# A change to a kernel

A Trainium2 kernel in Tile. Each change is traced through the code before it is run; then its result is given, and at the end why.

## The inputs

From the reference program:

~~~python
D_MODEL = 1024
BATCH = 1
SEQ = 1024
DEPTH = 1
D_MIX = D_MODEL
W_A = D_MIX // 2
HA_HEAD_DIM = 128
HA_HEADS = W_A // HA_HEAD_DIM
W_B = D_MIX - W_A
HB_HEAD_DIM = 64
HB_HEADS = W_B // HB_HEAD_DIM
HGRN_CHUNK = 64
DECAY_LORA = max(32, int(round(1.8 * W_B ** 0.5 / 32)) * 32)
AAA_LORA = max(32, int(round(1.8 * W_B ** 0.5 / 32)) * 32)
GATE_LORA = max(32, int(round(0.6 * W_B ** 0.8 / 32)) * 32)
N_HGRN_COLS = 4 * W_A
N_RWKV_COLS = 3 * W_B + DECAY_LORA + AAA_LORA + GATE_LORA
D_IN_PROJ = N_HGRN_COLS + N_RWKV_COLS
D_FF = ((8 * D_MODEL // 3 + 255) // 256) * 256
NORM_EPS = 1e-6
RWKV_GN_EPS = 64e-5
L2_EPS = 1e-12
kernel_name = 'hybrid_hgrn2_rwkv7_macaron'
_first_inputs = setup_inputs
~~~

The reference program's inputs, by name, type and shape:

~~~text
x: float32 [1, 1024, 1024]
ffn1_norm: float32 [1, 1024]
ffn1_w_gate: float32 [1, 1024, 2816]
ffn1_w_up: float32 [1, 1024, 2816]
ffn1_w_down: float32 [1, 2816, 1024]
mix_norm: float32 [1, 1024]
w_in: float32 [1, 1024, 3744]
hgrn_lb_logits: float32 [2, 512]
hgrn_out_norm: float32 [1, 512]
rwkv_shift_mu: float32 [1, 1696]
rwkv_w0: float32 [1, 512]
rwkv_w2: float32 [1, 32, 512]
rwkv_a0: float32 [1, 512]
rwkv_a2: float32 [1, 32, 512]
rwkv_g2: float32 [1, 96, 512]
rwkv_k_k: float32 [1, 512]
rwkv_k_a: float32 [1, 512]
rwkv_r_k: float32 [1, 8, 64]
rwkv_gn_w: float32 [1, 512]
rwkv_gn_b: float32 [1, 512]
w_out: float32 [1, 1024, 1024]
ffn2_norm: float32 [1, 1024]
ffn2_w_gate: float32 [1, 1024, 2816]
ffn2_w_up: float32 [1, 1024, 2816]
ffn2_w_down: float32 [1, 2816, 1024]
final_norm: float32 [1024]
~~~

## The kernel

This version passes the check below.

~~~python
import math
from contextlib import ExitStack
from types import SimpleNamespace
import concourse.bass as bass
import concourse.tile as tile
from concourse import mybir
from concourse._compat import with_exitstack
F32 = mybir.dt.float32
F32R = mybir.dt.float32r
U8 = mybir.dt.uint8
AF = mybir.ActivationFunctionType
ALU = mybir.AluOpType
P = 128
D = 1024
KD = 8
T = 1024
TB = 512
NB = T // TB
NF = 22
GROUPS = ((0, 4), (4, 4), (8, 4), (12, 4), (16, 3), (19, 3))
EPS = 1e-6
GN_EPS = 64e-5
C = 64
H = C // 2
NC = TB // C
CW = math.exp(-0.5)
NLOW = 64
NG = 96
AHEAD = 6000
RMS_AT = 4
SOON = 20000
COLS = {}
_n = 0
for _name, _w in (("n1", 8), ("nm", 8), ("n2", 8), ("nf", 8), ("lg", 8), ("onorm", 4), ("mu", 14),
                  ("w0", 4), ("a0", 4), ("k_k", 4), ("k_a", 4), ("r_k", 4), ("gn_w", 4), ("gn_b", 4)):
    COLS[_name] = (_n, _n + _w)
    _n += _w
NCOL = _n
def f32(ap):
    return ap.bitcast(F32)
class Half:
    def __init__(self, hi, lo):
        self.hi, self.lo = hi, lo
    def __getitem__(self, idx):
        return Half(self.hi[idx], self.lo[idx])
def split(E, raw, hi, lo):
    nc = E.nc
    nc.scalar.copy(out=hi, in_=raw)
    nc.vector.tensor_tensor(out=lo, in0=raw, in1=f32(hi), op=ALU.subtract)
    return Half(hi, lo)
def load_w(E, src, n):
    out = []
    with E.tc.high_priority(AHEAD):
        for i in range(0, n, 4):
            m = min(4, n - i) * P
            raw = E.wraw.tile([P, 512], F32, name="w_raw")
            E.nc.sync.dma_start(out=raw[:, :m], in_=src[:, i * P:i * P + m])
            hi = E.whl.tile([P, 512], F32R, name="w_hi")
            lo = E.whl.tile([P, 512], F32R, name="w_lo")
            w = split(E, raw[:, :m], hi[:, :m], lo[:, :m])
            out += [w[:, c:c + P] for c in range(0, m, P)]
    return out
def mm3(E, ps, pairs, at=None, hook=None):
    n = len(pairs)
    for i, (w, x) in enumerate(pairs):
        if i == at:
            hook()
        E.nc.tensor.matmul(ps, w.hi, x.hi, start=(i == 0), stop=False)
        E.nc.tensor.matmul(ps, w.hi, x.lo, start=False, stop=False)
        E.nc.tensor.matmul(ps, w.lo, x.hi, start=False, stop=(i == n - 1))
def psum(E):
    name = E.idle.pop(0) if E.idle else "psf"
    return getattr(E, name).tile([P, TB], F32, name=name)
def mix_rows(E, out, w, x, tile):
    hi, lo = tile(F32R), tile(F32R)
    s = split(E, x, hi, lo)
    E.nc.tensor.matmul(out, w, s.lo, start=True, stop=False)
    E.nc.tensor.matmul(out, w, s.hi, start=False, stop=True)
def rsqrt(E, out, in_, n, eps):
    E.nc.scalar.activation(out=out, in_=in_, func=AF.Sqrt, scale=1.0 / n, bias=eps)
    E.nc.vector.reciprocal(out=out, in_=out)
def rsqrt_act(E, out, in_, n, eps):
    E.nc.scalar.activation(out=out, in_=in_, func=AF.Ln, scale=1.0 / n, bias=eps)
    E.nc.scalar.activation(out=out, in_=out, func=AF.Exp, scale=-0.5)
def square_sum(E, xs):
    nc = E.nc
    with E.tc.high_priority(AHEAD):
        acc = None
        for k in range(KD):
            s = E.ft.tile([P, TB], F32, name="ft")
            nc.scalar.activation(out=s, in_=xs[k], func=AF.Square)
            if acc is not None:
                nc.vector.tensor_tensor(out=s, in0=acc, in1=s, op=ALU.add)
            acc = s
        hi, lo = (E.ft.tile([P, TB], F32R, name="ft") for _ in range(2))
        return split(E, acc, hi, lo)
def rstd_of(E, xs):
    nc = E.nc
    s = square_sum(E, xs)
    ps = E.psf.tile([P, TB], F32, name="psf")
    nc.tensor.matmul(ps, E.ones_r, s.lo, start=True, stop=False)
    nc.tensor.matmul(ps, E.ones_r, s.hi, start=False, stop=True)
    r = E.rs.tile([P, TB], F32, name="rs")
    with E.tc.high_priority(AHEAD):
        rsqrt(E, r, ps, D, E.eps)
    return r
def gain_split(E, xs, g, r=None):
    nc = E.nc
    out = []
    with E.tc.high_priority(AHEAD):
        for k in range(KD):
            hi = E.hp.tile([P, TB], F32R, name="h_hi")
            lo = E.hp.tile([P, TB], F32R, name="h_lo")
            if r is not None:
                h = E.ft.tile([P, TB], F32, name="ft")
                nc.vector.scalar_tensor_tensor(out=h, in0=xs[k], scalar=g[:, k:k + 1], in1=r, op0=ALU.mult, op1=ALU.mult)
                out.append(split(E, h, hi, lo))
                continue
            nc.scalar.activation(out=hi, in_=xs[k], func=AF.Copy, scale=g[:, k:k + 1])
            nc.vector.scalar_tensor_tensor(out=lo, in0=xs[k], scalar=g[:, k:k + 1], in1=f32(hi), op0=ALU.mult, op1=ALU.subtract)
            out.append(Half(hi, lo))
    return out
def ffn(E, xs, g, wgu, wdn, r=None, finish=None):
    nc = E.nc
    normed = r is not None
    h = gain_split(E, xs, g, r)
    wait = bool(E.idle)
    def rms():
        nonlocal r
        r = rstd_of(E, xs)
    def product(f, j, *at):
        w = load_w(E, wgu[f, :, j, :], KD)
        p = psum(E)
        mm3(E, p, list(zip(w, h)), *at)
        return p
    def gate(pg, pu, half):
        with E.tc.high_priority(AHEAD):
            s = E.ft.tile([P, TB], F32, name="ft")
            if normed:
                nc.scalar.activation(out=s, in_=pg, func=AF.Silu)
            else:
                nc.vector.tensor_tensor(out=s, in0=pg, in1=r, op=ALU.mult)
                nc.scalar.activation(out=s, in_=s, func=AF.Silu)
                nc.vector.tensor_tensor(out=s, in0=s, in1=r, op=ALU.mult)
            if half:
                nc.vector.scalar_tensor_tensor(out=s, in0=pu, scalar=0.5, in1=s, op0=ALU.mult, op1=ALU.mult)
            else:
                nc.vector.tensor_tensor(out=s, in0=pu, in1=s, op=ALU.mult)
            hi = E.ap.tile([P, TB], F32R, name="a_hi")
            lo = E.ap.tile([P, TB], F32R, name="a_lo")
            return split(E, s, hi, lo)
    late = []
    for f0, nf in GROUPS:
        a = []
        last = finish and f0 + nf == NF
        if last:
            w_last = finish.weights(E, wdn, f0, nf)
        for f in range(f0, f0 + nf):
            if wait and f == 1:
                late.append(product(f, 0, RMS_AT, rms))
            else:
                late += [product(f, j) for j in range(len(late) % 2, 2)]
            if wait and f == 0:
                continue
            if r is None:
                rms()
            a.append(gate(*late[:2], last))
            if wait and f == 1:
                late.append(product(f, 1))
                a.append(gate(*late[2:], last))
            late = []
        if last:
            finish(E, xs, a, w_last)
            return
        if f0 + nf < NF:
            late.append(product(f0 + nf, 0))
        for d in range(KD):
            w = load_w(E, wdn[d, :, f0 * P:(f0 + nf) * P], nf)
            p = E.psf.tile([P, TB], F32, name="psf")
            mm3(E, p, list(zip(w, a)))
            with E.tc.high_priority(AHEAD):
                nc.vector.scalar_tensor_tensor(out=xs[d], in0=p, scalar=0.5, in1=xs[d], op0=ALU.mult, op1=ALU.add)
class Finish:
    def __init__(self, nf_row, out):
        self.nf_row, self.out = nf_row, out
    def weights(self, E, wdn, f0, nf):
        nc = E.nc
        self.gain = []
        for h in range(2):
            t = E.ev.tile([P, TB + 1], F32, name="ev")[:, 0:TB]
            nc.sync.dma_start(out=t, in_=self.nf_row[:, h * TB:(h + 1) * TB].broadcast_to([P, TB]))
            self.gain.append(t)
        w = []
        with E.tc.high_priority(AHEAD):
            for h in range(2):
                for f in range(f0, f0 + nf):
                    raw = E.wraw.tile([P, 512], F32, name="w_raw")
                    nc.sync.dma_start(out=raw.rearrange("p (d c) -> p d c", c=P), in_=wdn[4 * h:4 * h + 4, :, f * P:(f + 1) * P].rearrange("d p c -> p d c"))
                    w.append(split(E, raw, E.sh.tile([P, TB], F32R, name="sh"), E.sr.tile([P, TB + 1], F32R, name="sr")[:, 0:TB]))
        return [w[:nf], w[nf:]]
    def __call__(self, E, xs, a, w):
        nc = E.nc
        E.idle = ["hq", "hq", "rq", "rq", "ry"]
        for t in range(TB // P):
            tok = slice(t * P, (t + 1) * P)
            ss = E.rw.tile([P, 2], F32, name="ff")
            y = []
            for h in range(2):
                p = psum(E)
                for d in range(4):
                    nc.tensor.matmul(p[:, d * P:(d + 1) * P], xs[4 * h + d][:, tok], E.ident, start=(d == 0), stop=False, is_transpose=True)
                for i, (x, m) in enumerate(zip(a, w[h])):
                    nc.tensor.matmul(p, x.hi[:, tok], m.hi, start=False, stop=False)
                    nc.tensor.matmul(p, x.lo[:, tok], m.hi, start=False, stop=False)
                    nc.tensor.matmul(p, x.hi[:, tok], m.lo, start=False, stop=(i == len(a) - 1))
                sq = E.rs.tile([P, TB], F32, name="rs")
                nc.scalar.activation(out=sq, in_=p, func=AF.Square, accum_out=ss[:, h:h + 1])
                o = E.ft.tile([P, TB], F32, name="ft")
                nc.vector.tensor_tensor(out=o, in0=p, in1=self.gain[h], op=ALU.mult)
                y.append(o)
            r = E.rw.tile([P, 1], F32, name="gf")
            nc.vector.tensor_tensor(out=r, in0=ss[:, 0:1], in1=ss[:, 1:2], op=ALU.add)
            rsqrt(E, r, r, D, E.eps)
            nc.scalar.activation(out=y[0], in_=y[0], func=AF.Copy, scale=r)
            nc.vector.tensor_scalar(out=y[1], in0=y[1], scalar1=r, scalar2=None, op0=ALU.mult)
            for h, q in enumerate((nc.scalar, nc.sync)):
                q.dma_start(out=self.out[tok, h * TB:(h + 1) * TB], in_=y[h])
def stack3(E, dst, raw, o, moving):
    nc = E.nc
    hi, lo, x = dst[o:o + 32], dst[32 - o:64 - o], dst[64:96]
    nc.scalar.copy(out=hi, in_=raw)
    if moving:
        nc.vector.tensor_tensor(out=lo, in0=raw, in1=f32(hi), op=ALU.subtract)
        nc.scalar.copy(out=x, in_=raw)
    else:
        nc.scalar.copy(out=lo, in_=raw)
        nc.vector.tensor_tensor(out=x, in0=raw, in1=f32(hi), op=ALU.subtract)
def project_in(E, b, xs, g, win, wlow, midway):
    nc = E.nc
    tc = E.tc
    h = gain_split(E, xs, g)
    def rms():
        nonlocal r
        r = rstd_of(E, xs)
    def proj(src, *at):
        w = load_w(E, src, KD)
        p = psum(E)
        mm3(E, p, list(zip(w, h)), *at)
        return p
    r = None
    low = [E.rw.tile([96, TB], F32R, name=f"low{i}") for i in range(2)]
    lraw = E.ev.tile([P, TB + 1], F32, name="ev")[0:NLOW, 0:TB]
    sgl = E.sr.tile([P, TB + 1], F32, name="sr")[0:NG, 0:TB]
    sg = [E.rw.tile([NG, TB], F32R, name=n) for n in ("sgh", "sgl")]
    ps = [proj(wlow[0]), proj(wlow[1]), proj(win[0], RMS_AT, rms)]
    for i, (dst, m) in enumerate(((lraw, NLOW), (sgl, NG))):
        p = ps[i]
        with tc.high_priority(AHEAD):
            e = E.ev.tile([P, TB + 1], F32, name="ev")
            nc.vector.tensor_tensor(out=e[0:m, 1:], in0=p[0:m], in1=r[0:m], op=ALU.mult)
            nc.gpsimd.tensor_copy(out=e[0:m, 0:1], in_=E.carry[0:m, b, 12 + i:13 + i])
            if b + 1 < NB:
                nc.gpsimd.tensor_copy(out=E.carry[0:m, b + 1, 12 + i:13 + i], in_=e[0:m, TB:TB + 1])
            shift(E, dst, e[0:m], 12 + i)
    with tc.high_priority(AHEAD):
        nc.scalar.activation(out=lraw[0:32], in_=lraw[0:32], func=AF.Tanh)
        nc.scalar.activation(out=sgl, in_=sgl, func=AF.Sigmoid)
        for i in range(2):
            stack3(E, low[i], lraw[32 * i:32 * i + 32], 32 * i, True)
        sg = split(E, sgl, *sg)
    pd = {}
    order = [n + str(j) for j in range(4) for n in "rkv"] + [n + str(j) for j in range(4) for n in "fiqg"]
    funcs = {"q": AF.Silu, "g": AF.Silu, "f": AF.Sigmoid}
    for ci, name in enumerate(order):
        p = proj(win[ci]) if ci else ps[2]
        if ci == len(order) - 6:
            ahead = midway()
        with tc.high_priority(AHEAD):
            e = E.ev.tile([P, TB + 1], F32, name="ev")
            nc.vector.tensor_tensor(out=e[:, 0:TB], in0=p, in1=r, op=ALU.mult)
            if name[0] in funcs:
                nc.scalar.activation(out=e[:, 0:TB], in_=e[:, 0:TB], func=funcs[name[0]])
            if name[0] in "rkv" and b + 1 < NB:
                nc.gpsimd.tensor_copy(out=E.carry[:, b + 1, ci:ci + 1], in_=e[:, TB - 1:TB])
            pd[name] = E.dram.tile([P, TB], F32, name="pd_" + name)
            nc.sync.dma_start(out=pd[name], in_=e[:, 0:TB])
    return low, sg, pd, ahead
def shift(E, dst, e, i):
    m = e.shape[0]
    E.nc.scalar.activation(out=dst, in_=e[:, 1:TB + 1], func=AF.Copy, scale=E.mu1[0:m, i:i + 1])
    E.nc.vector.scalar_tensor_tensor(out=dst, in0=e[:, 0:TB], scalar=E.mu[0:m, i:i + 1], in1=dst, op0=ALU.mult, op1=ALU.add)
def chunks(t):
    return t.rearrange("p (c s) -> p c s", s=C)
def hgrn_head(E, hd, pd, o_dst):
    nc = E.nc
    V, A, PE = nc.vector, nc.scalar, nc.tensor
    s2 = lambda dt=F32: E.sh.tile([P, TB], dt, name="sh")
    t4 = lambda t: t.rearrange("p (t f) -> p t f", f=P)
    def load(n):
        t = s2()
        nc.sync.dma_start(out=t, in_=pd[n + str(hd)])
        return t
    b = load("f")
    V.tensor_scalar(out=b, in0=b, scalar1=E.lb1[:, hd:hd + 1], scalar2=E.lb[:, hd:hd + 1], op0=ALU.mult, op1=ALU.add)
    k = s2()
    V.tensor_scalar(out=k, in0=b, scalar1=-1.0, scalar2=1.0, op0=ALU.mult, op1=ALU.add)
    A.activation(out=b, in_=b, func=AF.Ln)
    lf = b
    b = s2()
    V.tensor_tensor_scan(out=b, data0=E.scanm, data1=lf, initial=0.0, op0=ALU.mult, op1=ALU.add)
    vi = load("i")
    vp = E.hq.tile([P, 4, P], F32, name="hq")
    for t in range(4):
        PE.transpose(vp[:, t, :], vi[:, t * P:(t + 1) * P], E.ident)
    v = t4(s2())
    A.copy(out=v, in_=vp)
    d = s2()
    V.tensor_tensor(out=chunks(d), in0=chunks(b), in1=chunks(b)[:, :, H:H + 1].broadcast_to([P, NC, C]), op=ALU.subtract)
    e1 = s2()
    A.activation(out=e1, in_=d, func=AF.Exp)
    A.activation(out=d, in_=d, func=AF.Exp, scale=-1.0)
    qs = load("q")
    V.tensor_tensor(out=e1, in0=qs, in1=e1, op=ALU.mult)
    V.tensor_tensor(out=d, in0=k, in1=d, op=ALU.mult)
    sp = E.hq.tile([P, 4, P], F32, name="hq")
    for c in range(NC):
        t = c // 2
        o = (c % 2) * C
        PE.matmul(sp[o:o + C, t, o + H:o + C], d[:, c * C:(c + 1) * C], e1[:, c * C + H:(c + 1) * C], start=True, stop=True)
        PE.matmul(sp[o:o + H, t, o:o + H], d[:, c * C:c * C + H], e1[:, c * C:c * C + H], start=True, stop=True)
    for o in (0, C):
        V.copy_predicated(E.sc[o:o + C, :, o + H:o + C], E.mask_a[o:o + C, :, H:C], sp[o:o + C, :, o + H:o + C])
        V.copy_predicated(E.sc[o:o + H, :, o:o + H], E.mask_a[o:o + H, :, 0:H], sp[o:o + H, :, o:o + H])
    two = lambda t: t.rearrange("p (t h s) -> p t h s", h=2, s=C)
    at_ref, at_end = two(b)[:, :, :, H:H + 1], two(b)[:, :, :, C - 1:C]
    gf = E.rw.tile([P, 4, 2, 1], F32, name="gf")
    ff = E.rw.tile([P, 4, 2, 1], F32, name="ff")
    dd = E.rw.tile([P, 4, 2, 1], F32, name="dd")
    wx = E.rw.tile([P, 4, 1], F32, name="wx")
    dec = E.rw.tile([P, 4, 1], F32, name="dec")
    V.tensor_tensor(out=ff, in0=at_end, in1=at_ref, op=ALU.subtract)
    A.activation(out=gf, in_=at_ref, func=AF.Exp)
    A.activation(out=ff, in_=ff, func=AF.Exp)
    A.activation(out=dd, in_=at_end, func=AF.Exp)
    V.tensor_tensor(out=wx, in0=ff[:, :, 0, :], in1=gf[:, :, 1, :], op=ALU.mult)
    V.tensor_tensor(out=dec, in0=dd[:, :, 0, :], in1=dd[:, :, 1, :], op=ALU.mult)
    V.tensor_tensor(out=ff[:, :, 0, :], in0=ff[:, :, 0, :], in1=dd[:, :, 1, :], op=ALU.mult)
    V.tensor_tensor(out=gf[:, :, 1, :], in0=gf[:, :, 1, :], in1=dd[:, :, 0, :], op=ALU.mult)
    q2 = b.rearrange("p (x t s) -> p x t s", x=2, s=C)[:, 0]
    V.tensor_tensor(out=q2, in0=two(e1)[:, :, 1, :], in1=wx.broadcast_to([P, 4, C]), op=ALU.mult)
    xp = E.hq.tile([P, 4, C], F32, name="hq")
    for t in range(4):
        PE.matmul(xp[0:C, t, :], two(d)[:, t, 0, :], q2[:, t, :], start=True, stop=True)
    A.copy(out=E.sc[0:C, :, C:P], in_=xp[0:C])
    V.tensor_tensor(out=chunks(d), in0=chunks(d), in1=ff.rearrange("p t h x -> p (t h) x").broadcast_to([P, NC, C]), op=ALU.mult)
    V.tensor_tensor(out=chunks(e1), in0=chunks(e1), in1=gf.rearrange("p t h x -> p (t h) x").broadcast_to([P, NC, C]), op=ALU.mult)
    kp = E.hq.tile([P, 4, P], F32, name="hq")
    for t in range(4):
        PE.transpose(kp[:, t, :], d[:, t * P:(t + 1) * P], E.ident)
    kt = t4(s2())
    A.copy(out=kt, in_=kp)
    S = t4(s2())
    V.tensor_copy(out=S[:, 0, :], in_=E.S[hd])
    up = E.hq.tile([P, 4, P], F32, name="hq")
    for t in range(4):
        PE.matmul(up[:, t, :], kt[:, t, :], v[:, t, :], start=True, stop=True)
    for t in range(4):
        V.scalar_tensor_tensor(out=S[:, t + 1, :] if t < 3 else E.S[hd], in0=S[:, t, :], scalar=dec[:, t, :],
                               in1=up[:, t, :], op0=ALU.mult, op1=ALU.add)
    o = E.hq.tile([P, TB], F32, name="hq")
    for t in range(4):
        PE.matmul(o[:, t * P:(t + 1) * P], v[:, t, :], E.sc[:, t, :], start=True, stop=False)
        PE.matmul(o[:, t * P:(t + 1) * P], S[:, t, :], e1[:, t * P:(t + 1) * P], start=False, stop=True)
    sq = s2()
    A.activation(out=sq, in_=o, func=AF.Square)
    ss = E.hq.tile([P, TB], F32, name="hq")
    mix_rows(E, ss, E.ones_r, sq, s2)
    rsqrt(E, sq, ss, P, E.eps)
    V.tensor_tensor(out=sq, in0=o, in1=sq, op=ALU.mult)
    gs = load("g")
    V.scalar_tensor_tensor(out=sq, in0=sq, scalar=E.onorm[:, hd:hd + 1], in1=gs, op0=ALU.mult, op1=ALU.mult)
    nc.sync.dma_start(out=o_dst, in_=sq)
def rwkv_pair(E, b, j, jj, pd, low, g):
    nc = E.nc
    V, A, PE = nc.vector, nc.scalar, nc.tensor
    s2 = lambda dt=F32: E.sr.tile([P, TB + 1], dt, name="sr")
    s3 = lambda dt: s2(dt)[:, 0:TB]
    tk = lambda t: t[:, 0:TB]
    col = lambda t: t[:, j:j + 1]
    def load(i):
        ci = 3 * j + i
        e = s2()
        nc.sync.dma_start(out=e[:, 1:], in_=pd["rkv"[i] + str(j)])
        nc.gpsimd.tensor_copy(out=e[:, 0:1], in_=E.carry[:, b, ci:ci + 1])
        t = s2()
        shift(E, tk(t), e, ci)
        return tk(t)
    zp = E.rq.tile([P, TB], F32, name="rq")
    PE.matmul(zp, E.w3[0][:, j * P:(j + 1) * P], low[0], start=True, stop=True)
    ap = E.rq.tile([P, TB], F32, name="rq")
    PE.matmul(ap, E.w3[1][:, j * P:(j + 1) * P], low[1], start=True, stop=True)
    sw = tk(s2())
    A.activation(out=sw, in_=zp, func=AF.Sigmoid, bias=col(E.w0))
    asg = tk(s2())
    A.activation(out=asg, in_=ap, func=AF.Sigmoid, bias=col(E.a0))
    kx = load(1)
    sq = tk(s2())
    A.activation(out=sq, in_=kx, func=AF.Square, scale=col(E.k_k))
    ss = E.rq.tile([P, TB], F32, name="rq")
    mix_rows(E, ss, E.bones_r, sq, s3)
    V.tensor_scalar(out=sq, in0=ss, scalar1=1e-24, scalar2=None, op0=ALU.max)
    A.activation(out=sq, in_=sq, func=AF.Sqrt)
    V.reciprocal(out=sq, in_=sq)
    kp = tk(s2())
    V.tensor_scalar(out=kp, in0=asg, scalar1=-1.0, scalar2=col(E.k_a), op0=ALU.add, op1=ALU.mult)
    V.scalar_tensor_tensor(out=kp, in0=kp, scalar=1.0, in1=kx, op0=ALU.add, op1=ALU.mult)
    V.scalar_tensor_tensor(out=kx, in0=kx, scalar=col(E.k_k), in1=sq, op0=ALU.mult, op1=ALU.mult)
    V.tensor_tensor(out=asg, in0=kx, in1=asg, op=ALU.mult)
    cs = sq
    V.tensor_tensor_scan(out=cs, data0=E.scanm, data1=sw, initial=0.0, op0=ALU.mult, op1=ALU.add)
    A.activation(out=sw, in_=cs, func=AF.Exp, scale=-CW)
    V.scalar_tensor_tensor(out=g.ra[:, jj, :, 1, 1:C], in0=chunks(kx)[:, :, 1:C], scalar=-1.0, in1=chunks(sw)[:, :, 0:C - 1], op0=ALU.mult, op1=ALU.mult)
    V.tensor_scalar(out=g.ra[:, jj, :, 1, 0:1], in0=chunks(kx)[:, :, 0:1], scalar1=-1.0, scalar2=None, op0=ALU.mult)
    A.activation(out=cs, in_=cs, func=AF.Exp, scale=CW)
    V.tensor_copy(out=g.wc[:, jj, :], in_=chunks(sw)[:, :, C - 1])
    bk = E.t4.tile([P, NC, 2, C], F32, name="t4")
    V.tensor_tensor(out=bk[:, :, 1, :], in0=chunks(asg), in1=chunks(cs), op=ALU.mult)
    V.tensor_tensor(out=bk[:, :, 0, :], in0=chunks(kp), in1=chunks(cs), op=ALU.mult)
    r = load(0)
    V.tensor_tensor(out=g.ra[:, jj, :, 0, :], in0=chunks(r), in1=chunks(sw), op=ALU.mult)
    V.scalar_tensor_tensor(out=kp, in0=kp, scalar=col(E.r_k), in1=r, op0=ALU.mult, op1=ALU.mult)
    bs = E.rq.tile([P, TB], F32, name="rq")
    mix_rows(E, bs, E.bones_r, kp, s3)
    v = load(2)
    V.tensor_tensor(out=kp, in0=bs, in1=v, op=ALU.mult)
    nc.sync.dma_start(out=g.bonus[jj], in_=kp)
    for hf in range(2):
        c0 = hf * 4
        for hh in range(2):
            gp = E.rq.tile([P, 4, P], F32, name="rq")
            r = slice(hh * C, hh * C + C)
            for c in range(4):
                PE.matmul(gp[:, c, :], bk[r, c0 + c, :, :], g.ra[r, jj, c0 + c, :, :], start=True, stop=True)
            V.copy_predicated(E.gram[:, jj, hh, c0:c0 + 4, :], E.mask_b, gp)
        tp = E.rq.tile([P, 4, P], F32, name="rq")
        for c in range(4):
            PE.transpose(tp[:, c, :], bk[:, c0 + c, :, :], E.ident)
        A.copy(out=g.bkt[:, c0:c0 + 4, jj, :], in_=tp)
    vp = E.rq.tile([P, 4, P], F32, name="rq")
    for c in range(4):
        PE.transpose(vp[:, c, :], v[:, c * P:(c + 1) * P], E.ident)
    for i in range(2):
        A.copy(out=g.uv.rearrange("p (c i) j s -> p i c j s", i=2)[0:C, i, :, jj, :], in_=vp[i * C:i * C + C])
def rwkv_solve(E):
    nc = E.nc
    V, A, PE = nc.vector, nc.scalar, nc.tensor
    G = E.gram.rearrange("p j h c t -> p (j h c) t")
    lamd = E.dram.tile([64, H, H], F32, name="lamd")
    for bl in range(2):
        o = C + bl * H
        nc.sync.dma_start(out=lamd[bl * 32:bl * 32 + 32].rearrange("u s t -> s u t"), in_=G[o:o + H, :, o:o + H])
    lam = E.t4.tile([64, H, H], F32, name="t4")
    nc.sync.dma_start(out=lam, in_=lamd)
    th = E.t4.tile([64, H, H], F32, name="t4")
    V.memset(th, 0.0)
    V.memset(th.rearrange("u s t -> u (s t)")[:, 0:H * H:H + 1], 1.0)
    stmp = E.sr.tile([P, TB + 1], F32, name="sr")[0:64, 0:256]
    for i in range(H - 1):
        n = H - 1 - i
        sh = [64, i + 1, n]
        tmp = stmp[:, :(i + 1) * n].rearrange("u (s t) -> u s t", t=n)
        V.tensor_tensor(out=tmp, in0=th[:, 0:i + 1, i:i + 1].broadcast_to(sh), in1=lam[:, i:i + 1, i + 1:H].broadcast_to(sh), op=ALU.mult)
        V.tensor_tensor(out=th[:, 0:i + 1, i + 1:H], in0=th[:, 0:i + 1, i + 1:H], in1=tmp, op=ALU.add)
    V.tensor_copy(out=lam[0:32], in_=th[0:32].rearrange("u s t -> u t s"))
    thd = E.dram.tile([2, 2, 2, NC, H, H], F32, name="thd")
    t1d = E.dram.tile([32, H, H], F32, name="t1d")
    nc.sync.dma_start(out=thd.rearrange("b j h c s t -> (b j h c) s t"), in_=th)
    nc.sync.dma_start(out=t1d, in_=lam[0:32])
    t11 = []
    for jj in range(2):
        t = E.sr.tile([P, TB + 1], F32, name="sr")[C:C + H, 0:TB].rearrange("t (u s) -> t u s", s=H)
        nc.sync.dma_start(out=t, in_=t1d[jj * 16:jj * 16 + 16].rearrange("u t s -> t u s"))
        t11.append(t.rearrange("t (h c) s -> t h c s", h=2))
    for hh in range(2):
        for bl in range(2):
            o = hh * C + bl * H
            for jj in range(2):
                nc.sync.dma_start(out=E.theta[o:o + H, jj, :, bl * H:bl * H + H], in_=thd[bl, jj, hh].rearrange("c s t -> s c t"))
    w1 = E.rq.tile([P, 2, NC, H], F32, name="rq")
    w1s = E.sr.tile([P, TB + 1], F32, name="sr")[:, 0:TB].rearrange("p (j c s) -> p j c s", j=2, c=NC)
    for jj in range(2):
        for c in range(NC):
            for hh in range(2):
                o = hh * C + H
                PE.matmul(w1[o:o + H, jj, c, :], E.gram[C:C + H, jj, hh, c, C + H:P], t11[jj][:, hh, c, :], start=True, stop=True, tile_position=(C, o))
    A.copy(out=w1s[H:C], in_=w1[H:C])
    V.tensor_copy(out=w1s[C + H:P], in_=w1[C + H:P])
    x = E.rq.tile([P, 2, NC, H], F32, name="rq")
    for jj in range(2):
        for c in range(NC):
            for hh in range(2):
                o = hh * C
                PE.matmul(x[o:o + H, jj, c, :], w1s[o + H:o + C, jj, c, :], E.theta[o + H:o + C, jj, c, H:C], start=True, stop=True, tile_position=(o + H, o))
    A.copy(out=E.theta[0:H, :, :, H:C], in_=x[0:H])
    V.tensor_copy(out=E.theta[C:C + H, :, :, H:C], in_=x[C:C + H])
def rwkv_chain(E, M, g):
    nc = E.nc
    V, A, PE = nc.vector, nc.scalar, nc.tensor
    ra, bkt, uv = g.ra, g.bkt, g.uv
    for hf in range(2):
        yp = E.ry.tile([P, 2, 4 * C], F32, name="ry")
        for c in range(4):
            cc = hf * 4 + c
            z = E.rq.tile([P, 2, C], F32, name="rq")
            for jj in range(2):
                for hh in range(2):
                    o = hh * C
                    r = slice(o, o + C)
                    PE.matmul(z[r, jj, :], ra[r, jj, cc, 1, :], M[r, jj, :], start=True, stop=False, tile_position=(o, o))
                    PE.matmul(z[r, jj, :], E.gram[:, jj, hh, cc, C:P], uv[:, cc, jj, r], start=False, stop=True, tile_position=(0, o))
            A.copy(out=E.zbd[0:C, :, 0, :], in_=z[0:C])
            V.tensor_copy(out=E.zbd[C:P, :, 1, :], in_=z[C:P])
            u = E.rq.tile([P, 2, P], F32, name="rq")
            for jj in range(2):
                PE.matmul(u[C:P, jj, :], E.theta[:, jj, cc, :], E.zbd[:, jj, :, :], start=True, stop=True, tile_position=(0, C))
            A.copy(out=uv[C:P, cc, :, :], in_=u[C:P])
            m = E.rq.tile([P, 2, C], F32, name="rq")
            for jj in range(2):
                for hh in range(2):
                    r = slice(hh * C, hh * C + C)
                    PE.matmul(m[r, jj, :], bkt[:, cc, jj, r], uv[:, cc, jj, r], start=True, stop=True, tile_position=(0, hh * C))
            for jj in range(2):
                for hh in range(2):
                    o = hh * C
                    r = slice(o, o + C)
                    yo = yp[r, jj, c * C:(c + 1) * C]
                    PE.matmul(yo, uv[:, cc, jj, r], E.gram[:, jj, hh, cc, 0:C], start=True, stop=False, tile_position=(0, o))
                    PE.matmul(yo, M[r, jj, :], ra[r, jj, cc, 0, :], start=False, stop=True, tile_position=(o, o))
            Mn = E.rm.tile([P, 2, C], F32, name="mst")
            V.tensor_tensor(out=Mn, in0=m, in1=M, op=ALU.add)
            V.tensor_tensor(out=Mn, in0=Mn, in1=g.wc[:, :, cc:cc + 1].broadcast_to([P, 2, C]), op=ALU.mult)
            M = Mn
        A.copy(out=g.y[:, :, hf * 4 * C:(hf + 1) * 4 * C], in_=yp)
    return M
def rwkv_post(E, j, y, sgl, bonus, o_dst):
    nc = E.nc
    V, A, PE = nc.vector, nc.scalar, nc.tensor
    s2 = lambda dt=F32: E.sr.tile([P, TB + 1], dt, name="sr")[:, 0:TB]
    bo = s2()
    nc.sync.dma_start(out=bo, in_=bonus)
    yc = E.ry.tile([P, TB], F32, name="ry")
    mix_rows(E, yc, E.cent_r, y, s2)
    sq = s2()
    A.activation(out=sq, in_=yc, func=AF.Square)
    var = E.rq.tile([P, TB], F32, name="rq")
    mix_rows(E, var, E.bones_r, sq, s2)
    rsqrt(E, sq, var, C, E.epsg)
    V.tensor_tensor(out=sq, in0=yc, in1=sq, op=ALU.mult)
    V.tensor_scalar(out=sq, in0=sq, scalar1=E.gn_w[:, j:j + 1], scalar2=E.gn_b[:, j:j + 1], op0=ALU.mult, op1=ALU.add)
    V.tensor_tensor(out=sq, in0=sq, in1=bo, op=ALU.add)
    gp = E.rq.tile([P, TB], F32, name="rq")
    mm3(E, gp, [(E.g2[:, j * P:(j + 1) * P], sgl)])
    V.tensor_tensor(out=sq, in0=gp, in1=sq, op=ALU.mult)
    nc.sync.dma_start(out=o_dst, in_=sq)
def mixer(E, b, low, sgl, pd, od):
    nc = E.nc
    for gi in range(2):
        g = SimpleNamespace(
            ra=E.rw.tile([P, 2, NC, 2, C], F32, name="ra"),
            bkt=E.rw.tile([P, NC, 2, P], F32, name="bkt"),
            uv=E.rw.tile([P, NC, 2, P], F32, name="uv"),
            wc=E.rw.tile([P, 2, NC], F32, name="wc"),
            bonus=[E.dram.tile([P, TB], F32, name=f"bonus{jj}") for jj in range(2)])
        g.y = g.ra.rearrange("p j c x s -> p j (c x s)")[:, :, 0:TB]
        nc.gpsimd.memset(g.uv[C:P], 0.0)
        for jj in range(2):
            rwkv_pair(E, b, 2 * gi + jj, jj, pd, low, g)
        with E.tc.high_priority(SOON):
            rwkv_solve(E)
            E.M[gi] = rwkv_chain(E, E.M[gi], g)
        for jj in range(2):
            j = 2 * gi + jj
            rwkv_post(E, j, g.y[:, jj, :], sgl, g.bonus[jj], od[4 + j])
        for hd in (2 * gi, 2 * gi + 1):
            hgrn_head(E, hd, pd, od[hd])
def out_operands(E, od):
    nc = E.nc
    o = []
    with E.tc.high_priority(AHEAD):
        for k in range(KD):
            t = E.ft.tile([P, TB], F32, name="ft")
            nc.sync.dma_start(out=t, in_=od[k])
            hi = E.hp.tile([P, TB], F32R, name="h_hi")
            lo = E.hp.tile([P, TB], F32R, name="h_lo")
            o.append(split(E, t, hi, lo))
    return o
def project_out(E, o, xpark, wout, midway):
    nc = E.nc
    xs = []
    for d in range(KD):
        w = load_w(E, wout[d], KD)
        p = psum(E)
        mm3(E, p, list(zip(w, o)))
        if d == 0:
            midway()
        with E.tc.high_priority(AHEAD):
            x = E.xp.tile([P, TB], F32, name="x")
            nc.sync.dma_start(out=x, in_=xpark[d])
            nc.vector.tensor_tensor(out=x, in0=p, in1=x, op=ALU.add)
            xs.append(x)
    return xs
def constants(E, w2a2, g2):
    nc = E.nc
    V, G = nc.vector, nc.gpsimd
    k = E.const
    E.ones = k.tile([P, P], F32, name="ones")
    V.memset(E.ones, 1.0)
    E.eps = k.tile([P, 1], F32, name="eps")
    V.memset(E.eps, EPS)
    E.epsg = k.tile([P, 1], F32, name="epsg")
    V.memset(E.epsg, GN_EPS)
    E.mu1 = k.tile([P, 14], F32, name="mu1")
    V.tensor_scalar(out=E.mu1, in0=E.mu, scalar1=-1.0, scalar2=1.0, op0=ALU.mult, op1=ALU.add)
    E.carry = k.tile([P, NB, 14], F32, name="carry")
    G.memset(E.carry, 0.0)
    E.ident = k.tile([P, P], F32, name="ident")
    G.affine_select(out=E.ident, in_=E.ones, pattern=[[1, P]], compare_op=ALU.is_equal, fill=0.0, base=0, channel_multiplier=-1)
    bones = E.sh.tile([P, TB], F32, name="sh")[:, 0:P]
    G.memset(bones, 0.0)
    for o in (0, C):
        G.memset(bones[o:o + C, o:o + C], 1.0)
    E.cent_r, E.bones_r, E.ones_r = (k.tile([P, P], F32R, name=n) for n in ("cent_r", "bones_r", "ones_r"))
    V.scalar_tensor_tensor(out=E.cent_r, in0=bones, scalar=-1.0 / C, in1=E.ident, op0=ALU.mult, op1=ALU.add)
    V.tensor_copy(out=E.bones_r, in_=bones)
    V.tensor_copy(out=E.ones_r, in_=E.ones)
    E.scanm = k.tile([P, TB], F32, name="scanm")
    G.memset(E.scanm, 1.0)
    G.memset(chunks(E.scanm)[:, :, 0:1], 0.0)
    E.mask_a = k.tile([P, 4, C], U8, name="mask_a")
    E.mask_b = k.tile([P, 4, P], U8, name="mask_b")
    on = E.ones.rearrange("p (x f) -> p x f", x=1).broadcast_to([P, 4, P])
    t = E.sh.tile([P, TB], F32, name="sh").rearrange("p (t f) -> p t f", f=P)
    for r in (slice(0, C), slice(C, P)):
        G.affine_select(out=t[r, :, 0:C], in_=on[r, :, 0:C], pattern=[[0, 4], [1, C]], compare_op=ALU.is_ge, fill=0.0, base=0, channel_multiplier=-1)
        G.affine_select(out=t[r, :, C:P], in_=on[r, :, C:P], pattern=[[0, 4], [1, C]], compare_op=ALU.is_gt, fill=0.0, base=0, channel_multiplier=-1)
    V.tensor_copy(out=E.mask_a, in_=t[:, :, 0:C])
    V.tensor_copy(out=E.mask_b, in_=t)
    E.sc = k.tile([P, 4, P], F32, name="sc")
    G.memset(E.sc, 0.0)
    E.gram = k.tile([P, 2, 2, NC, P], F32, name="gram")
    G.memset(E.gram, 0.0)
    E.theta = k.tile([P, 2, NC, C], F32, name="theta")
    G.memset(E.theta, 0.0)
    E.zbd = k.tile([P, 2, 2, C], F32, name="zbd")
    G.memset(E.zbd, 0.0)
    wraw = E.sh.tile([P, TB], F32, name="sh")[0:64]
    nc.sync.dma_start(out=wraw, in_=w2a2)
    E.w3 = [k.tile([96, 512], F32R, name=f"w3{i}") for i in range(2)]
    for i in range(2):
        stack3(E, E.w3[i], wraw[32 * i:32 * i + 32], 32 * i, False)
    raw = E.sh.tile([P, TB], F32, name="sh")[0:NG]
    nc.sync.dma_start(out=raw, in_=g2)
    E.g2 = split(E, raw, k.tile([NG, 512], F32R, name="g2h"), k.tile([NG, 512], F32R, name="g2l"))
    S = k.tile([P, 4, P], F32, name="S")
    G.memset(S, 0.0)
    E.S = [S[:, h, :] for h in range(4)]
    E.M = []
    for gi in range(2):
        m = E.rm.tile([P, 2, C], F32, name="mst")
        G.memset(m, 0.0)
        E.M.append(m)
def lower_bound(E):
    nc = E.nc
    V = nc.vector
    k = E.const
    m = k.tile([P, 4], F32, name="lbm")
    V.tensor_tensor(out=m, in0=E.lg[:, 0:4], in1=E.lg[:, 4:8], op=ALU.max)
    e = k.tile([P, 2, 4], F32, name="lbe")
    for i in range(2):
        V.tensor_tensor(out=e[:, i, :], in0=E.lg[:, 4 * i:4 * i + 4], in1=m, op=ALU.subtract)
    nc.scalar.activation(out=e, in_=e, func=AF.Exp)
    V.tensor_tensor(out=m, in0=e[:, 0, :], in1=e[:, 1, :], op=ALU.add)
    V.reciprocal(out=m, in_=m)
    E.lb = k.tile([P, 4], F32, name="lb")
    V.tensor_tensor(out=E.lb, in0=e[:, 0, :], in1=m, op=ALU.mult)
    E.lb1 = k.tile([P, 4], F32, name="lb1")
    V.tensor_scalar(out=E.lb1, in0=E.lb, scalar1=-1.0, scalar2=1.0, op0=ALU.mult, op1=ALU.add)
@with_exitstack
def tile_hybrid_macaron(ctx: ExitStack, tc: tile.TileContext, x, cols, wgu1, wd1, win, wlow, w2a2, g2, wout, wgu2, wd2, nf_row, out, out_last):
    nc = tc.nc
    def pool(name, bufs, **kw):
        return ctx.enter_context(tc.tile_pool(name=name, bufs=bufs, **kw))
    PS = bass.MemoryType.PSUM
    E = SimpleNamespace(
        nc=nc, tc=tc, const=pool("const", 1), wraw=pool("wraw", 5), whl=pool("whl", 3), ft=pool("ft", 3), rs=pool("rs", 2),
        hp=pool("hp", 8), ap=pool("ap", 4), xp=pool("xp", 8),
        ev=pool("ev", 2), rw=pool("rw", 1), rm=pool("rm", 4), t4=pool("t4", 2), sh=pool("sh", 6), sr=pool("sr", 6),
        psf=pool("psf", 3, space=PS), hq=pool("hq", 2, space=PS), rq=pool("rq", 2, space=PS), ry=pool("ry", 1, space=PS),
        dram=pool("dram", 2, space=bass.MemoryType.DRAM), idle=[])
    def load_x(b):
        xs = []
        for k in range(KD):
            t = E.xp.tile([P, TB], F32, name="x")
            with tc.high_priority(AHEAD if b == 0 else 0):
                (nc.scalar if b + k == 0 else nc.sync).dma_start(out=t, in_=x[:, k, b * TB:(b + 1) * TB])
            xs.append(t)
        return xs
    def front(b, xs, r):
        E.idle = [] if b else ["hq", "hq"]
        ffn(E, xs, E.n1, wgu1, wd1, r)
        park = []
        for k in range(KD):
            t = E.dram.tile([P, TB], F32, name=f"park{k}")
            nc.sync.dma_start(out=t, in_=xs[k])
            park.append(t)
        def following():
            if b + 1 == NB:
                return None
            nxt = load_x(b + 1)
            return nxt, rstd_of(E, nxt)
        E.idle = ["hq", "hq"]
        return park, project_in(E, b, xs, E.nm, win, wlow, following)
    def final(b, xs):
        r = rstd_of(E, xs)
        with tc.high_priority(AHEAD):
            for k in range(KD):
                o = E.ft.tile([P, TB], F32, name="ft")
                nc.vector.scalar_tensor_tensor(out=o, in0=xs[k], scalar=E.nf[:, k:k + 1], in1=r, op0=ALU.mult, op1=ALU.mult)
                nc.sync.dma_start(out=out[:, k, b * TB:(b + 1) * TB], in_=o)
    vec = E.const.tile([P, NCOL], F32, name="vec")
    nc.scalar.dma_start(out=vec, in_=cols)
    for n, (lo, hi) in COLS.items():
        setattr(E, n, vec[:, lo:hi])
    nxt = load_x(0), None
    constants(E, w2a2, g2)
    ods = [[E.dram.tile([P, TB], F32, name=f"od{k}") for k in range(KD)] for b in range(NB)]
    parks = []
    for b in range(NB):
        park, (low, sgl, pd, nxt) = front(b, *nxt)
        parks.append(park)
        if b == 0:
            lower_bound(E)
        mixer(E, b, low, sgl, pd, ods[b])
    xs = None
    for b in range(NB):
        o = out_operands(E, ods[b])
        E.idle = ["hq", "hq"] if b else []
        xs = project_out(E, o, parks[b], wout, lambda: b and final(b - 1, xs))
        E.idle = ["rq", "rq"] if b else []
        ffn(E, xs, E.n2, wgu2, wd2, finish=Finish(nf_row, out_last) if b + 1 == NB else None)
def _pack(inp):
    import numpy as np
    g = {k: np.asarray(v) for k, v in inp.items()}
    ct = np.ascontiguousarray
    ks = lambda w: w.reshape(KD, P, w.shape[1]).transpose(1, 0, 2)
    def colchunks(w):
        n = w.shape[1] // P
        return w.reshape(KD, P, n, P).transpose(2, 1, 0, 3)
    def gu(a, b):
        return ct(np.stack([colchunks(a), colchunks(b)], 2).reshape(NF, P, 2, KD * P))
    def dn(w):
        return ct(w.reshape(NF, P, KD, P).transpose(2, 1, 0, 3).reshape(KD, P, NF * P))
    w = g["w_in"][0]
    at = {"q": 0, "f": 512, "i": 1024, "g": 1536, "r": 2048, "k": 2560, "v": 3072}
    order = [(n, j) for j in range(4) for n in "rkv"] + [(n, j) for j in range(4) for n in "fiqg"]
    win = ct(np.stack([ks(w[:, at[n] + j * P:at[n] + (j + 1) * P]).reshape(P, KD * P) for n, j in order]))
    lo = 2048 + 1536
    wlow = np.zeros((2, P, KD, P), np.float32)
    wlow[0, :, :, 0:NLOW] = ks(w[:, lo:lo + NLOW])
    wlow[1, :, :, 0:NG] = ks(w[:, lo + NLOW:lo + NLOW + NG])
    wlow = wlow.reshape(2, P, KD * P)
    vec = np.zeros((P, NCOL), np.float32)
    def put(name, v):
        a, z = COLS[name]
        vec[:, a:z] = v.reshape(z - a, P).T
    put("n1", g["ffn1_norm"][0])
    put("nm", g["mix_norm"][0])
    put("n2", g["ffn2_norm"][0])
    put("nf", g["final_norm"])
    put("lg", g["hgrn_lb_logits"])
    put("onorm", g["hgrn_out_norm"][0])
    mu = g["rwkv_shift_mu"][0]
    a = COLS["mu"][0]
    for j in range(4):
        for i in range(3):
            vec[:, a + 3 * j + i] = mu[i * 512 + j * P:i * 512 + (j + 1) * P]
    vec[0:NLOW, a + 12] = mu[1536:1536 + NLOW]
    vec[0:NG, a + 13] = mu[1536 + NLOW:]
    for n in ("w0", "a0", "k_k", "k_a", "r_k", "gn_w", "gn_b"):
        put(n, g["rwkv_" + n][0])
    return {
        "x": ct(g["x"][0].T.reshape(KD, P, T).transpose(1, 0, 2)),
        "cols": vec,
        "wgu1": gu(g["ffn1_w_gate"][0], g["ffn1_w_up"][0]),
        "wd1": dn(g["ffn1_w_down"][0]),
        "win": win,
        "wlow": wlow,
        "w2a2": ct(np.concatenate([g["rwkv_w2"][0], g["rwkv_a2"][0]], 0)),
        "g2": ct(g["rwkv_g2"][0]),
        "wout": ct(colchunks(g["w_out"][0]).reshape(KD, P, KD * P)),
        "wgu2": gu(g["ffn2_w_gate"][0], g["ffn2_w_up"][0]),
        "wd2": dn(g["ffn2_w_down"][0]),
        "nf_row": ct(g["final_norm"].reshape(1, D)),
    }
_INS = ["x", "cols", "wgu1", "wd1", "win", "wlow", "w2a2", "g2", "wout", "wgu2", "wd2", "nf_row"]
def kernel(**inputs):
    import numpy as _np
    import concourse.bacc as _bacc
    from concourse.bass_utils import run_bass_kernel_spmd as _run
    packed = _pack(inputs)
    nc = _bacc.Bacc("TRN2", target_bir_lowering=False, num_devices=1)
    arrays, args = {}, []
    for name in _INS:
        a = packed[name]
        arrays[f"in_{name}_dram"] = a
        args.append(nc.dram_tensor(f"in_{name}_dram", a.shape, mybir.dt.from_np(a.dtype), kind="ExternalInput").ap())
    args.append(nc.dram_tensor("out_0_dram", (P, KD, T - TB), F32, kind="ExternalOutput").ap())
    args.append(nc.dram_tensor("out_1_dram", (TB, D), F32, kind="ExternalOutput").ap())
    with tile.TileContext(nc) as tc:
        tile_hybrid_macaron(tc, *args)
    r = _run(nc, [arrays], core_ids=[0])
    y = r.results[0]["out_0_dram"].transpose(1, 0, 2).reshape(D, T - TB).T
    return _np.concatenate([y, r.results[0]["out_1_dram"]], 0).reshape(1, T, D)
~~~

## The check

Each version is built for the chip and then run in the instruction-level simulator with its race detector on. The run must end, and the outputs must be finite and agree with the reference within bounds. A version can fail by a data race, a semaphore race, a deadlock, NaN or inf, wrong values, a read of memory that it has not written, or a refusal by the build. The simulator fills memory that was never written with NaN and refuses most reads of bytes that still belong to an earlier tile. Tile gives a tile its slot at its first write; tiles of one tag take their slots in the order in which the code first writes them, while other ready work may be reordered; a deadlock over slots is found when the kernel is built. The race detector takes semaphore waits and drains, with what follows from them, as order. Queue order serves between TensorE's matmuls and transposes, except in the row-tile case below; on another engine it does not order a compute instruction's write after an earlier compute instruction's read, whatever the distance. It also counts as data races, when nothing orders them, two engines on one PSUM bank and 32-partition quadrant, reads included; two matmuls from different row tiles of one tiling mode into one bank and quadrant; and two Pool instructions in which different Q7 cores both read or both write the same 16 partitions, the cores being counted from each operand's start partition. A wait on an engine's compute instruction covers its earlier compute instructions. Most reads of SBUF or PSUM bytes last written under another tensor's name are refused, padding included.

## Change 1, to the kernel above

~~~diff
--- before.py
+++ after.py
@@ -26,6 +26,8 @@
 CW = math.exp(-0.5)
 NLOW = 64
 NG = 96
+NTOK = 256
+TOK_AT = 1
 AHEAD = 6000
 RMS_AT = 4
 SOON = 20000
@@ -48,17 +50,20 @@
     nc.scalar.copy(out=hi, in_=raw)
     nc.vector.tensor_tensor(out=lo, in0=raw, in1=f32(hi), op=ALU.subtract)
     return Half(hi, lo)
+def load_piece(E, src):
+    m = src.shape[1]
+    with E.tc.high_priority(AHEAD):
+        raw = E.wraw.tile([P, 512], F32, name="w_raw")
+        E.nc.sync.dma_start(out=raw[:, :m], in_=src)
+        hi = E.whl.tile([P, 512], F32R, name="w_hi")
+        lo = E.whl.tile([P, 512], F32R, name="w_lo")
+        return split(E, raw[:, :m], hi[:, :m], lo[:, :m])
 def load_w(E, src, n):
     out = []
-    with E.tc.high_priority(AHEAD):
-        for i in range(0, n, 4):
-            m = min(4, n - i) * P
-            raw = E.wraw.tile([P, 512], F32, name="w_raw")
-            E.nc.sync.dma_start(out=raw[:, :m], in_=src[:, i * P:i * P + m])
-            hi = E.whl.tile([P, 512], F32R, name="w_hi")
-            lo = E.whl.tile([P, 512], F32R, name="w_lo")
-            w = split(E, raw[:, :m], hi[:, :m], lo[:, :m])
-            out += [w[:, c:c + P] for c in range(0, m, P)]
+    for i in range(0, n, 4):
+        m = min(4, n - i) * P
+        w = load_piece(E, src[:, i * P:i * P + m])
+        out += [w[:, c:c + P] for c in range(0, m, P)]
     return out
 def mm3(E, ps, pairs, at=None, hook=None):
     n = len(pairs)
@@ -98,8 +103,8 @@
     nc = E.nc
     s = square_sum(E, xs)
     ps = E.psf.tile([P, TB], F32, name="psf")
-    nc.tensor.matmul(ps, E.ones_r, s.lo, start=True, stop=False)
-    nc.tensor.matmul(ps, E.ones_r, s.hi, start=False, stop=True)
+    nc.tensor.matmul(ps, E.ones_r, s.hi, start=True, stop=False)
+    nc.tensor.matmul(ps, E.ones_r, s.lo, start=False, stop=True)
     r = E.rs.tile([P, TB], F32, name="rs")
     with E.tc.high_priority(AHEAD):
         rsqrt(E, r, ps, D, E.eps)
@@ -235,29 +240,61 @@
     else:
         nc.scalar.copy(out=lo, in_=raw)
         nc.vector.tensor_tensor(out=x, in0=raw, in1=f32(hi), op=ALU.subtract)
-def project_in(E, b, xs, g, win, wlow, midway):
+def project_in(E, b, xs, g, win, wtok, midway):
     nc = E.nc
     tc = E.tc
     h = gain_split(E, xs, g)
-    def rms():
-        nonlocal r
-        r = rstd_of(E, xs)
-    def proj(src, *at):
-        w = load_w(E, src, KD)
-        p = psum(E)
-        mm3(E, p, list(zip(w, h)), *at)
-        return p
-    r = None
     low = [E.rw.tile([96, TB], F32R, name=f"low{i}") for i in range(2)]
     lraw = E.ev.tile([P, TB + 1], F32, name="ev")[0:NLOW, 0:TB]
     sgl = E.sr.tile([P, TB + 1], F32, name="sr")[0:NG, 0:TB]
     sg = [E.rw.tile([NG, TB], F32R, name=n) for n in ("sgh", "sgl")]
-    ps = [proj(wlow[0]), proj(wlow[1]), proj(win[0], RMS_AT, rms)]
+    pd = {"i": E.dram.tile([TB, 512], F32, name="pd_i")}
+    def tokens(w_cols, n, banks, at=None, hook=None):
+        each = TB // P // len(banks)
+        ps = [getattr(E, name).tile([P, TB], F32, name=name) for name in banks]
+        ps = [p[:, i * n:(i + 1) * n] for p in ps for i in range(each)]
+        for k in range(KD):
+            if k == at:
+                hook()
+            w = load_piece(E, w_cols[:, k * n:(k + 1) * n])
+            for t, p in enumerate(ps):
+                x = h[k][:, t * P:(t + 1) * P]
+                opens, closes = k == 0 and t % each == 0, k == KD - 1 and t % each == each - 1
+                nc.tensor.matmul(p, x.hi, w.hi, start=opens, stop=False)
+                nc.tensor.matmul(p, x.lo, w.hi, start=False, stop=False)
+                nc.tensor.matmul(p, x.hi, w.lo, start=False, stop=closes)
+        return ps
+    def evacuate(p, t, c, dst):
+        n = p.shape[1]
+        e = E.ft.tile([P, TB], F32, name="ft")[:, 0:n]
+        nc.scalar.activation(out=e, in_=p, func=AF.Copy, scale=rt[:, t:t + 1])
+        nc.sync.dma_start(out=pd["i"][t * P:(t + 1) * P, dst:dst + n - c], in_=e[:, c:n])
+        return e
+    def rms():
+        nonlocal r
+        r = rstd_of(E, xs)
+    r = None
+    first = tokens(wtok[:, 0:KD * NTOK], NTOK, ("hq", "hq"))
+    second = tokens(wtok[:, KD * NTOK:], 512 + NLOW + NG - NTOK, ("rq", "rq", "ry", "psf"), TOK_AT, rms)
+    rp = E.psf.tile([P, TB], F32, name="psf")[:, 0:4]
+    for t in range(4):
+        nc.tensor.matmul(rp[:, t:t + 1], r[:, t * P:(t + 1) * P], E.ident[:, 0:1], start=True, stop=True)
+    rt = E.rw.tile([P, 4], F32, name="rt")
+    lows = [E.psf.tile([P, TB], F32, name="psf") for _ in range(2)]
+    with tc.high_priority(AHEAD):
+        nc.vector.tensor_copy(out=rt, in_=rp)
+        for t, p in enumerate(first):
+            e = evacuate(p, t, NLOW + NG, 0)
+            for i in range(2):
+                nc.tensor.transpose(lows[i][:, t * P:(t + 1) * P], e[:, i * P:(i + 1) * P], E.ident)
+        for t, p in enumerate(second):
+            evacuate(p, t, 0, NTOK - NLOW - NG)
+    parts = (((lows[0][P - 32:P], 0, 32), (lows[1][0:32], 32, NLOW)), ((lows[0][0:NG], 0, NG),))
     for i, (dst, m) in enumerate(((lraw, NLOW), (sgl, NG))):
-        p = ps[i]
         with tc.high_priority(AHEAD):
             e = E.ev.tile([P, TB + 1], F32, name="ev")
-            nc.vector.tensor_tensor(out=e[0:m, 1:], in0=p[0:m], in1=r[0:m], op=ALU.mult)
+            for p, o, z in parts[i]:
+                nc.scalar.copy(out=e[o:z, 1:], in_=p)
             nc.gpsimd.tensor_copy(out=e[0:m, 0:1], in_=E.carry[0:m, b, 12 + i:13 + i])
             if b + 1 < NB:
                 nc.gpsimd.tensor_copy(out=E.carry[0:m, b + 1, 12 + i:13 + i], in_=e[0:m, TB:TB + 1])
@@ -268,11 +305,11 @@
         for i in range(2):
             stack3(E, low[i], lraw[32 * i:32 * i + 32], 32 * i, True)
         sg = split(E, sgl, *sg)
-    pd = {}
-    order = [n + str(j) for j in range(4) for n in "rkv"] + [n + str(j) for j in range(4) for n in "fiqg"]
+    order = [n + str(j) for j in range(4) for n in "rkv"] + [n + str(j) for j in range(4) for n in "fqg"]
     funcs = {"q": AF.Silu, "g": AF.Silu, "f": AF.Sigmoid}
     for ci, name in enumerate(order):
-        p = proj(win[ci]) if ci else ps[2]
+        p = psum(E)
+        mm3(E, p, list(zip(load_w(E, win[ci], KD), h)))
         if ci == len(order) - 6:
             ahead = midway()
         with tc.high_priority(AHEAD):
@@ -308,12 +345,8 @@
     lf = b
     b = s2()
     V.tensor_tensor_scan(out=b, data0=E.scanm, data1=lf, initial=0.0, op0=ALU.mult, op1=ALU.add)
-    vi = load("i")
-    vp = E.hq.tile([P, 4, P], F32, name="hq")
-    for t in range(4):
-        PE.transpose(vp[:, t, :], vi[:, t * P:(t + 1) * P], E.ident)
     v = t4(s2())
-    A.copy(out=v, in_=vp)
+    nc.sync.dma_start(out=v, in_=pd["i"].rearrange("(t p) c -> p t c", p=P)[:, :, hd * P:(hd + 1) * P])
     d = s2()
     V.tensor_tensor(out=chunks(d), in0=chunks(b), in1=chunks(b)[:, :, H:H + 1].broadcast_to([P, NC, C]), op=ALU.subtract)
     e1 = s2()
@@ -686,7 +719,7 @@
     E.lb1 = k.tile([P, 4], F32, name="lb1")
     V.tensor_scalar(out=E.lb1, in0=E.lb, scalar1=-1.0, scalar2=1.0, op0=ALU.mult, op1=ALU.add)
 @with_exitstack
-def tile_hybrid_macaron(ctx: ExitStack, tc: tile.TileContext, x, cols, wgu1, wd1, win, wlow, w2a2, g2, wout, wgu2, wd2, nf_row, out, out_last):
+def tile_hybrid_macaron(ctx: ExitStack, tc: tile.TileContext, x, cols, wgu1, wd1, win, wtok, w2a2, g2, wout, wgu2, wd2, nf_row, out, out_last):
     nc = tc.nc
     def pool(name, bufs, **kw):
         return ctx.enter_context(tc.tile_pool(name=name, bufs=bufs, **kw))
@@ -719,7 +752,7 @@
             nxt = load_x(b + 1)
             return nxt, rstd_of(E, nxt)
         E.idle = ["hq", "hq"]
-        return park, project_in(E, b, xs, E.nm, win, wlow, following)
+        return park, project_in(E, b, xs, E.nm, win, wtok, following)
     def final(b, xs):
         r = rstd_of(E, xs)
         with tc.high_priority(AHEAD):
@@ -762,13 +795,11 @@
         return ct(w.reshape(NF, P, KD, P).transpose(2, 1, 0, 3).reshape(KD, P, NF * P))
     w = g["w_in"][0]
     at = {"q": 0, "f": 512, "i": 1024, "g": 1536, "r": 2048, "k": 2560, "v": 3072}
-    order = [(n, j) for j in range(4) for n in "rkv"] + [(n, j) for j in range(4) for n in "fiqg"]
+    order = [(n, j) for j in range(4) for n in "rkv"] + [(n, j) for j in range(4) for n in "fqg"]
     win = ct(np.stack([ks(w[:, at[n] + j * P:at[n] + (j + 1) * P]).reshape(P, KD * P) for n, j in order]))
     lo = 2048 + 1536
-    wlow = np.zeros((2, P, KD, P), np.float32)
-    wlow[0, :, :, 0:NLOW] = ks(w[:, lo:lo + NLOW])
-    wlow[1, :, :, 0:NG] = ks(w[:, lo + NLOW:lo + NLOW + NG])
-    wlow = wlow.reshape(2, P, KD * P)
+    wtok = ks(np.concatenate([w[:, lo + NLOW:lo + NLOW + NG], w[:, lo:lo + NLOW], w[:, at["i"]:at["i"] + 512]], 1))
+    wtok = ct(np.concatenate([wtok[:, :, :NTOK].reshape(P, -1), wtok[:, :, NTOK:].reshape(P, -1)], 1))
     vec = np.zeros((P, NCOL), np.float32)
     def put(name, v):
         a, z = COLS[name]
@@ -794,7 +825,7 @@
         "wgu1": gu(g["ffn1_w_gate"][0], g["ffn1_w_up"][0]),
         "wd1": dn(g["ffn1_w_down"][0]),
         "win": win,
-        "wlow": wlow,
+        "wtok": wtok,
         "w2a2": ct(np.concatenate([g["rwkv_w2"][0], g["rwkv_a2"][0]], 0)),
         "g2": ct(g["rwkv_g2"][0]),
         "wout": ct(colchunks(g["w_out"][0]).reshape(KD, P, KD * P)),
@@ -802,7 +833,7 @@
         "wd2": dn(g["ffn2_w_down"][0]),
         "nf_row": ct(g["final_norm"].reshape(1, D)),
     }
-_INS = ["x", "cols", "wgu1", "wd1", "win", "wlow", "w2a2", "g2", "wout", "wgu2", "wd2", "nf_row"]
+_INS = ["x", "cols", "wgu1", "wd1", "win", "wtok", "w2a2", "g2", "wout", "wgu2", "wd2", "nf_row"]
 def kernel(**inputs):
     import numpy as _np
     import concourse.bacc as _bacc
~~~

### Trace

**Step 1. The diff, hunk by hunk.**
- Constants: `NTOK = 256`, `TOK_AT = 1`.
- `load_piece` is the body of `load_w` cut out. It keeps tags `w_raw`, `w_hi`, `w_lo`, and `load_w` calls it per 512 columns.
- `rstd_of`: the hi matmul now opens the group and lo closes it, in one `psf` bank.
- `project_in`: low-rank and `i` columns are computed tokens-on-partitions in banks hq, hq, rq, rq, ry, psf. New items are `rp` (psf), `rt` (rw), `lows` (two psf), eight `ft` evacuations and DRAM tile `pd_i` [512, 512].
- The two low inputs are copied out of `lows` by ScalarE. `order` drops "i" (28 to 24 entries).
- `hgrn_head`: the `vi` load, four transposes and a copy become one DMA into `v`.
- `_pack`, `_INS` and signatures: `wlow` becomes `wtok`; `win` loses four chunks.

**Step 2. Packing against slicing.** `wtok` is NG 96 + NLOW 64 + 512 = 672 columns per k, split at 256, leaving 416. The kernel uses `512 + NLOW + NG - NTOK` = 416. First part: `wtok[:, 0:2048]`, k=0 columns 0:256, k=7 columns 1792:2048. Second part: 3328 columns, k=7 at 2912:3328. Pieces of 256 and 416 fit the 512-wide tiles, and only `raw[:, :m]` is read.

**Step 3. The shared hq bank.** For `first`, `each` = 2, so one bank holds t=0 in columns 0:256 and t=1 in 256:512. Does t=1 lose its first term, or wipe t=0? `opens` is true only for k=0, t=0 (and t=2 in the other bank). That start clears the bank's bits. The t=1 first matmul has start=False, meets clear bits and overwrites; later ones add. The Trainium skill's PSUM page gives exactly this as a legal idiom for disjoint columns. The opening matmul needs `x.hi` and `w.hi`, the same tiles as t=1's first, so nothing makes t=1 ready earlier. `closes` falls on t=1, k=7. `second` has `each` = 1: a full group per bank, 416 columns = 1664 bytes, inside 2 KiB.

**Step 4. Slots of psf (3 bufs).** First writes in order: `second[3]`, the `rstd_of` bank, `rp`, `lows[0]`, `lows[1]`. Does `lows[0]` wait on `second[3]`, which is evacuated after ft tiles that the transposes must release? Under strict rotation that would be a cycle. The printed code excludes rotation: `mst` has four slots, M0 and M1 occupy two, and group 0 writes eight more while M1 stays live until group 1. Only reuse of any freed slot lets that pass. Here the rstd slot frees after `rsqrt`, and `rp`'s after `tensor_copy(out=rt, in_=rp)`. Neither needs `lows`, so two slots open while `second[3]` is held.

**Step 5. Other slots.** `ft`: the hook's square-sum tiles precede the evacuations in code. Each evacuation tile is released by its store and, for the first four, by transposes into already placed `lows`. `ev` (2): `e` of i=0, then `lraw` at its shift, then `e` of i=1 in the slot freed by that shift. hq, rq, ry for b=1 wait for mixer(0), which takes none of psf, ft or whl. The loop's first two `psum` calls take hq after the `first` evacuations. No cycle shows.

**Step 6. rt.** `rp[m, t] = sum_k r[k, t*128+m] * ident[k, 0]` = `r[0, t*128+m]`. Every row of `r` is equal because `ones_r` sums over all partitions, so this is the token's rstd. Both operands are F32. Four start=True matmuls share a bank, but clearing bits keeps data and the columns differ. `rp` is read only in its four written columns.

**Step 7. Evacuation and low rows.** First, t=3: `e[:, 160:256]` goes to `pd_i[384:512, 0:96]`. Second: dst 96, 416 columns, ends at 512. All of `pd_i` is written. Transposes: `lows[0]` rows 0:96 are NG, 96:128 are NLOW 0:32; `lows[1]` rows 0:32 are NLOW 32:64. `parts` takes those rows, with starts 96, 0 and 0 and destinations 0, 32 and 0. These bring in the `r` factor through ACT scale, replacing the removed multiply. `e[0:m, 1:]` is wholly written before `shift`; column 0 still comes from `carry`.

**Step 8. Bank conflicts.** ScalarE reads `first[0]` while PE could still write t=1 in the same bank? Both are one tile, and Tile serializes two engines on one bank of a tensor. `lows` is read by ScalarE alone after the transposes. All new matmuls have K=128, so no different row tiles arise.

**Step 9. hgrn v.** The rearrangement gives `v[p, t, c]` = `pd_i[t*128+p, hd*128+c]`, the layout that the old transposes produced, and "i" had no activation. Both sides step partitions only in dim 0 on the SBUF side. The eight stores and the load name the same DRAM tile, so the dependency is tracked; the removed `vi` frees an `sh` slot.

**Step 10. Indices and names.** "rkv" entries keep ci 0..11, so carry columns stand. `midway` fires at ci=18, and `ahead` is set. `rt` and `r` are bound before `evacuate` runs.

**Step 11. Space.** SBUF per partition before: const 39768, wraw 10240, whl 12288, ft 6144, rs 4096, hp 32768, ap 16384, xp 16384, ev 4104, rw 32960, rm 2048, t4 8192, sh 12288, sr 12312. The sum is 209976 of about 212,800. Padding small tiles to 32 bytes adds some 400, and `rt` adds 32. It fits. PSUM remains eight banks.

**Step 12. Weighing.** No step reached a failure. The riskiest access is the t=1 half of each hq bank, written without a start; `opens, closes = k == 0 and t % each == 0, ...` closes it. Next is psf pressure around `lows`, closed by the `rt` copy releasing `rp`. The forecast is a pass.

Verdict before the run: it passes the check (chance of passing: 86 in 100).

### Result

The version passed the check.

## Why change 1 passed

A near version deadlocked:

~~~text
DeadlockException: Deadlock detected!
Tile uv_5427 (needed by I-5431, InstMemset from kernel.py::608) is waiting for a slot of tag 'uv' (without tag= or offset=, a tile's tag is its name) of pool 'rw' (bufs=1); all of that tag's slots are held by uv_4529.
Tile x_12386 (needed by I-12387, InstDMACopy from kernel.py::641) is waiting for a slot of tag 'x' (without tag= or offset=, a tile's tag is its name) of pool 'xp' (bufs=8); all of that tag's slots are held by x_4251, x_4253, x_4255, x_4257, x_4259, x_4261, x_4263, x_4265.
[cut]
~~~

From that version to this one:

~~~diff
--- before.py
+++ after.py
@@ -277,5 +277,5 @@
     first = tokens(wtok[:, 0:KD * NTOK], NTOK, ("hq", "hq"))
     second = tokens(wtok[:, KD * NTOK:], 512 + NLOW + NG - NTOK, ("rq", "rq", "ry", "psf"), TOK_AT, rms)
-    rp = E.hq.tile([P, TB], F32, name="hq")[:, 0:4]
+    rp = E.psf.tile([P, TB], F32, name="psf")[:, 0:4]
     for t in range(4):
         nc.tensor.matmul(rp[:, t:t + 1], r[:, t * P:(t + 1) * P], E.ident[:, 0:1], start=True, stop=True)
~~~

The easiest place to break is the loop between `rp` and the banks of `first`. `first = tokens(..., ("hq", "hq"))` fills both slots of `hq` (`bufs=2`). Its banks are released only by `evacuate`, which scales by `rt[:, t:t + 1]`. `rt` is copied from `rp`. So `rp` must get a slot without waiting for `first`.

The line `rp = E.psf.tile([P, TB], F32, name="psf")[:, 0:4]` ensures this. Of three `psf` slots, `second[3]` holds one and the `rstd_of` bank one, freed by `rsqrt`. `rp` takes the third.

In the near version `rp` was an `hq` tile. It needed a slot held by `first`, whose release needed `rt`, hence `rp`: a cycle on every schedule. That follows from the code and the rules that a slot is given at first write and that tiles of one tag take their slots in the order in which the code first writes them.

The visible message does not name `hq`; that line is likely in the cut part. What it shows fits downstream: `uv_5427` waits on `uv_4529`, likely the first group of `mixer` in block 0, which cannot finish without `low`. The `x` tiles stay held behind it. Only the `rp` line differs, so the cause is tied to it. The deadlock arose at build time, so no program reached a chip.

The trace in hindsight. The forecast was right. Step 4 decided it: it placed `rp` in `psf`, and noted that `rsqrt` and `tensor_copy(out=rt, in_=rp)` free slots without needing `lows`. It did not spell out the sharper loop, that `first` holds both `hq` slots until `rt` exists; it tested only the pressure around `lows`. Step 12 accordingly ranked the shared `hq` bank as riskiest.

Recounted: 672 columns split 256 and 416, `midway` at 18, 209976 bytes before padding, eight PSUM banks.

The pass settles the slot doubts of steps 4 and 5 and, within the check, the start-flag doubt of step 3. Step 4's rejection of strict rotation rests on an inference from `mst`, which the pass supports.

To carry over. When a change adds a PSUM tile whose result is needed to evacuate tiles already held, check that its tag has a slot those tiles do not occupy; count the slots at its first write.
